# A change to a kernel

A Trainium2 kernel in raw Bass. Each change is traced through the code before it is run; then its result is given, and at the end why.

## The inputs

From the reference program:

~~~python
D_MODEL = 2048
BATCH = 1
SEQ = 256
DEPTH = 2
EXPAND = 2
D_INNER = EXPAND * D_MODEL
CONV_K = 4
EPS = 1e-6
LRU_WIDTH = D_INNER // 2
LRU_BLOCKS = 16
LRU_BLOCK = LRU_WIDTH // LRU_BLOCKS
LRU_C = 8.0
MLSTM_WIDTH = D_INNER - LRU_WIDTH
MLSTM_HEADS = 4
MLSTM_DV = MLSTM_WIDTH // MLSTM_HEADS
MLSTM_DQK = MLSTM_DV // 2
MLSTM_CHUNK = 64
MLSTM_GATE_IN = MLSTM_HEADS * (2 * MLSTM_DQK + MLSTM_DV)
EVEN_IN = LRU_WIDTH + MLSTM_WIDTH + D_INNER
SSD_HEADDIM = 64
SSD_HEADS = D_INNER // SSD_HEADDIM
SSD_GROUPS = 8
SSD_HPG = SSD_HEADS // SSD_GROUPS
SSD_STATE = 128
SSD_CHUNK = 128
SSD_CONV_DIM = D_INNER + 2 * SSD_GROUPS * SSD_STATE
SSD_IN = D_INNER + SSD_CONV_DIM + SSD_HEADS
N_EVEN = (DEPTH + 1) // 2
N_ODD = DEPTH // 2
DEPTH_2 = 1
D_SSM = 1024
SSM_GROUP = 16
N_SSM_GROUPS = D_SSM // SSM_GROUP
SSM_STATE = 64
SSM_DT_MIN = 1e-3
SSM_DT_MAX = 1e-1
GLA_HEADS = 4
GLA_DK = 128
GLA_DV = 256
GLA_GATE_RANK = 16
GLA_GATE_NORM = 16.0
GLA_CHUNK = 32
DIFF_HEADS = 4
def setup_inputs(seed=0):
    out = dict(first_inputs(seed))
    for name, value in second_inputs(seed + 1).items():
        if name != "x":
            out[name + "_2"] = value
    return out
def setup_inputs(seed=0):
    import zlib
    import numpy as np
    out = dict(_drawn_inputs(seed))
    spreads = {}
    factors = {'e_lru_ba': 8.0, 'e_lru_bx': 6.327, 'diff_lam_q1_2': 3.238}
    for name, (base, spread) in spreads.items():
        noise = np.random.default_rng([zlib.crc32(name.encode()), seed]).standard_normal(out[name].shape)
        drawn = base * np.exp(spread * noise) if base else spread * noise
        out[name] = __import__('jax').numpy.asarray(drawn.astype(out[name].dtype))
    for name, factor in factors.items():
        out[name] = (out[name] * factor).astype(out[name].dtype)
    return out
~~~

## The kernel

This version passes the check below. Parts that the changes do not touch are left out, as marked.

~~~python
from collections import namedtuple
from contextlib import ExitStack
import numpy as np
from concourse import mybir
F32 = mybir.dt.float32
F32R = mybir.dt.float32r
ACT = mybir.ActivationFunctionType
ALU = mybir.AluOpType
AX = mybir.AxisListType.X
MUL, ADD, SUB, MAX, MIN = ALU.mult, ALU.add, ALU.subtract, ALU.max, ALU.min
UB = 8
NB = 7
# ... lines 13 to 39 left out
Tile = namedtuple("Tile", "kind args w c width x form")
Part = namedtuple("Part", "tile ks first last")
Go = namedtuple("Go", "chain args")
End = namedtuple("End", "chain args")
Now = namedtuple("Now", "step args")
# ... lines 45 to 52 stand in the diff
    return Tile(kind, args, w, c, width, x, form)
def whole(t, kt):
    return Part(t, list(range(kt)), True, True)
GATES = [(n, 0) for n in range(6)] + [(n, 1) for n in range(6)] + [(n, c) for n in range(6, 16) for c in range(2)]
SLOT = {g: i % 4 for i, g in enumerate(GATES)}
def gb(n):
    return whole(tile("gb", (n,), "gla_w_br_2", 128 * n, "gos"), 8)
def db(n):
    return whole(tile("db", (n,), "diff_w_br_2", 128 * n, "dos"), 8)
def plan():
    p = []
    first = [tile("xm", (0, j), "e_w_in", 2048 + 128 * j) for j in range(4)]
    p.append(Now("norm0", (0,)))
    for k in range(16):
        if k < 15:
            p.append(Now("norm0", (k + 1,)))
        if k == 15:
            p.append(Now("consts", ()))
            p.append(Now("nend", (0,)))
        for t in first:
            p.append(Part(t, [k], k == 0, k == 15))
    for h in range(5):
# ... lines 75 to 77 left out
        if h > 0:
            g = h - 1
            if h == 4:
                p.append(End("xm", (3, 3)))
# ... lines 82 to 89 left out
    p += [End("q", (3, 1)), End("k", (3, 1))] + [End("v", (3, j)) for j in range(4)] + [End("o", (3, 3))]
    p.append(Go("gates", ()))
    for j in range(16):
        p.append(whole(tile("z", (j,), "e_w_in", 6144 + 128 * j), 16))
    p += [End("z", (15,)), End("gates", ())]
    p += [Now("lru0", ()), Go("lruc", ()), Go("heads", ())]
    for q in range(9):
        if q < 8:
            p.append(whole(tile("xl", (2 * q,), "e_w_in", 128 * (2 * q)), 16))
        if q:
# ... lines 100 to 102 left out
            p.append(Go("tail", (q - 1,)))
        if q < 8:
# ... lines 105 to 107 left out
            if q:
                p.append(End("tail", (q - 1,)))
    p += [End("heads", ()), Now("x1", ())]
    p += out_proj("eo", "e_w_out", list(range(16, 32)) + list(range(14)), [14, 15], "ys1", [End("tail", (7,))])
    p.append(Now("st1", ()))
    dt = tile("dt", (), "o_w_in", 10240, width=64)
    p += [Part(dt, list(range(15)), True, False), Now("nend", (1,)), Part(dt, [15], False, True), Go("dts", ())]
    for g in range(8):
# ... lines 116 to 118 left out
        if g == 0:
            p.append(End("dts", ()))
        if g == 7:
            p.append(Now("x2", ()))
        for j in range(4):
            p.append(whole(tile("zs", (g, j), "o_w_in", 512 * g + 128 * j), 16))
            if j == 0:
# ... lines 126 to 140 stand in the diff
            p.append(Go("dec", (h,)))
        if h % 2 == 0:
            p.append(whole(tile("gv", (h // 2,), "w_in_2", 2048 + 512 * (h // 2), form="t", width=512), 16))
        p.append(whole(tile("gq", (h,), "w_in_2", 1024 + 128 * h), 16))
        p.append(whole(tile("gk", (h,), "w_in_2", 1536 + 128 * h), 16))
        for j in range(2):
            p.append(whole(tile("gr", (h, j), "w_in_2", 3072 + 256 * h + 128 * j), 16))
        if h == 0:
            p += [End("decs", ()), Go("dec", (0,))]
        p.append(End("dec", (h,)))
        if h > 1:
            p.append(End("gla", (h - 2,)))
        p.append(Go("gla", (h,)))
    p.append(Go("lam", ()))
    for h in range(4):
        if h % 2 == 0:
            p.append(whole(tile("dv", (h // 2,), "w_in_2", 6160 + 512 * (h // 2), form="t", width=512), 16))
        for j in range(2):
            p.append(whole(tile("dq", (h, j), "w_in_2", 4112 + 256 * h + 128 * j), 16))
        for j in range(2):
            p.append(whole(tile("dq", (h, 2 + j), "w_in_2", 5136 + 256 * h + 128 * j), 16))
        if h == 0:
            p += [End("gla", (2,)), End("lam", ()), Now("dbl", ())]
        elif h == 1:
            p.append(End("gla", (3,)))
        else:
            p.append(End("diff", (h - 2,)))
        p.append(Go("diff", (h,)))
    for n, c in GATES:
        p.append(whole(tile("g12", (n, c), "w_in_2", 7184 + 2048 * (c + 1) + 128 * n), 16))
        if (n, c) == (5, 0):
            p += [gb(4), gb(5), End("diff", (2,)), End("diff", (3,))]
        elif (n, c) in ((1, 0), (3, 0)):
            p += [gb(n - 1), gb(n)]
        elif (n, c) in ((1, 1), (3, 1), (5, 1)):
            p += [db(n - 1), db(n)]
        elif n > 5 and n % 2 and c:
            p += [gb(n - 1), gb(n), db(n - 1), db(n)]
    for n in range(16):
# ... lines 180 to 188 stand in the diff
    for i in range(43):
        if i:
            p.append(whole(tile("up", (i, 0), "ffn_w_up_2", 128 * i, form="w"), 16))
        p.append(whole(tile("up", (i, 1), "ffn_w_up_2", 5504 + 128 * i, form="w"), 16))
    dn = [tile("dn", (n,), "ffn_w_down_2", 128 * n, "hs", form="w") for n in range(16)]
    p += [Part(dn[n], list(range(42)), True, False) for n in range(2)] + [End("up", (42, 1))]
    p += [Part(dn[n], [42], False, True) for n in range(2)] + [whole(dn[n], 43) for n in range(2, 16)]
    p += [End("dn", (15,)), Now("last", ())]
    return p
def out_proj(kind, w, early, late, x, between):
    t = [tile(kind, (n,), w, 128 * n, x, form="w") for n in range(16)]
    p = [Part(t[n], early, True, False) for n in range(4)] + between
    p += [Part(t[n], late, False, True) for n in range(4)]
    p += [Part(t[n], early + late, True, True) for n in range(4, 16)]
    return p
# ... lines 204 to 216 left out
NUNITS = -(-len(ORDER) // UB)
assert len(ORDER) % UB == 0
# ... lines 219 to 257 left out
class Lane:
    def __init__(self, e, sem, marks):
        self.e, self.sem, self.n, self.marks, self.met = e, sem, 0, marks, {}
    def one(self, *names):
        self.n += 1
        for name in names:
            self.marks[name] = (self.sem, self.n)
        return self.sem, 1
    def note(self, name):
        self.marks[name] = (self.sem, self.n)
# ... lines 268 to 270 left out
    def wait_ge(self, sem, n):
        if self.met.get(sem.name, 0) < n:
            self.met[sem.name] = n
            self.e.wait_ge(sem, n)
# ... lines 275 to 279 left out
class Map:
    def __init__(self, nc, base, end):
        self.nc, self.at, self.end = nc, base, end
    def __call__(self, name, cols, dt=F32, rows=128):
        t = self.nc.alloc_sbuf_tensor_at(name, [rows, cols], dt, offset=self.at)
        self.at += (cols * 4 + 31) // 32 * 32
        assert self.at <= self.end, (name, self.at, self.end)
        return t[:, :]
def v3(ap, a):
    return ap.rearrange("p (a b) -> p a b", a=a)
def flat(ap):
    return ap.rearrange("p a b -> p (a b)")
def build(nc, args, out, scratch, sums):
    ctx = ExitStack()
    with ctx:
# ... lines 295 to 316 left out
        m = Map(nc, w1 + 5120, end)
        X0 = v3(m("X0", 16 * 256), 16)
        m = Map(nc, R0, end)
# ... lines 320 to 322 left out
        m = Map(nc, w1, end)
# ... lines 324 to 327 left out
        m = Map(nc, w1, end)
# ... lines 329 to 332 left out
        m = Map(nc, top_at, end)
        RC = m("RC", 512, rows=4)
        AT = m("AT", 8)
        m = Map(nc, w1, end)
# ... lines 337 to 346 left out
        m = Map(nc, m.at, top_at)
# ... lines 348 to 352 left out
        SPT = [m(f"SPt{i}", 16) for i in range(3)]
        m = Map(nc, XT, end)
        m.at += 2048
# ... lines 356 to 361 stand in the diff
        CSX, DTR = ZB[0:64, 0, :], ZB[0:64, 1, :]
        XDT = v3(m("XDT", 1024), 2)
        CBm = m("CBm", 384)
# ... lines 365 to 369 left out
        m = Map(nc, XT + 2048, end)
# ... lines 371 to 375 left out
        m = Map(nc, R0, end)
        GOS = v3(m("GOS", 8 * 512, F32R), 8)
        r1 = m.at
        m = Map(nc, R0 + 4096, r1)
        GX, GY, CUM = m("GX", 1024), m("GY", 1024), m("CUM", 1024)
        m = Map(nc, r1, end)
        PSM = v3(m("PSM", 16 * 256), 16)
        DOS = v3(m("DOS", 8 * 512, F32R), 8)
        r2 = m.at
        MS = v3(Map(nc, R0, end)("MS", 16 * 512, F32R), 16)
# ... lines 386 to 397 stand in the diff
        BX = [v3(m(f"BX{i}", 512), 2) for i in range(2)]
        BS = [v3(m(f"BS{i}", 512), 2) for i in range(2)]
        PT = m("PT", 256)
# ... lines 401 to 409 stand in the diff
        GR = [v3(m(f"GR{i}", 512), 2) for i in range(2)]
        GVT = [v3(m("GVT0", 1024), 2), v3(DBI, 2)]
        GE1s = [m("GE10", 256), GE11]
# ... lines 413 to 420 left out
        MAG = P1[2]
        OB = v3(m("OB", 512), 2)
        m = Map(nc, r1, r2)
# ... lines 424 to 428 left out
        DST, LQ, DNW = P1[0][:, 0:16], P1[0][:, 16:24], P1[0][:, 24:26]
        SG = DQ0
        VB = v3(flat(DVT0), 4)
        m = Map(nc, R0, XT)
# ... lines 433 to 440 left out
        raw_in = [sem(f"raw_in{i}") for i in range(NB)]
        csb_in = [sem(f"csb_in{i}") for i in range(NCSB)]
        loads = ["cst", "cv", "cs", "wif", "x1", "st1", "x2", "st2", "b1", "b2", "c1", "c2", "wg", "db", "x3"]
# ... lines 444 to 450 stand in the diff
            return marks[name if name in marks else name[0]] if counted else (sp_none, 0)
        def bank(*user):
            return PS[where[user]] if counted else PS[0]
# ... lines 454 to 459 left out
            return FW[:, k:k + 1] if L == 2 else cv(["e_norm", "o_norm", "", "norm_ffn"][L], k)
        ident, ones = cs("ident"), cs("ones")
        LAYER = {"e_w_in": 0, "o_w_in": 1, "w_in_2": 2, "ffn_w_up_2": 3}
# ... lines 463 to 478 stand in the diff
                where[user] = b
                return PS[b]
            def mm(dst, l, r, start=True, stop=True):
                return pe.e.matmul(dst, l, r, start=start, stop=stop, skip_group_check=True)
            def moving(t, k):
# ... lines 484 to 486 left out
                if t.x == "xc":
                    pe.wait_ge(*at("xc", t.args[0]))
                    return XCS[t.args[0] % 2][:, k, :]
                if t.x == "xm":
                    pe.wait_ge(*at("xmr", t.args[0]))
                    return XMS[t.args[0] % 2][:, k, :]
                if t.x == "lru":
                    pe.wait_ge(*at("xll", t.args[0]))
                    return YS1[:, t.args[0], :]
# ... lines 496 to 498 left out
                if t.x == "ys2":
                    pe.wait_ge(*at("y2", k // 4))
# ... lines 501 to 552 left out
            def nend(L):
                pe.wait_ge(*at("cs"))
                pe.wait_ge(*at("sq", L, 15))
                mm(take("side", "nsum", L)[:, 0:256], ones, RSB).then_inc(*pe.one(("nsum", L)))
                if L == 2:
                    pe.wait_ge(*at("sq1", L, 15))
                    mm(take("side", "nsum1", L)[:, 0:256], ones, RS1).then_inc(*pe.one(("nsum1", L)))
# ... lines 560 to 595 left out
            def heads(s):
                h, s = divmod(s, 16)
                Q, K, VT = QKV[h]
                if s == 0:
                    b0 = take("side", "at0", h)
                    pe.wait_ge(*at("rc"))
                    mm(b0, ident[0:4, h:h + 1].to_broadcast([4, 128]), RC).then_inc(*pe.one(("at0", h)))
# ... lines 603 to 607 left out
                    mm(b1[:, 256:384], K[:, 1, 128:256], Q[:, 1, 128:256], False, True).then_inc(*pe.one(("at1", h)))
# ... lines 609 to 633 left out
            def ssd(g, s):
# ... lines 635 to 666 left out
            def rst():
                b = take("side", "rst")
                pe.wait_ge(*at("rs", 2))
                mm(b[:, 0:1], RSB[0:1, 0:128], ones[0:1, 0:1])
                mm(b[:, 1:2], RSB[0:1, 128:256], ones[0:1, 0:1]).then_inc(*pe.one(("rst0",)))
            def ring3():
                rings.update(main=[0, 1, 2], side=[3, 4, 5, 6], y=[7])
            def ring4():
                rings.update(main=[0, 1, 2, 3], side=[4, 5, 6, 7], y=[])
            def s5(s):
                for m, r in s5_pairs(s):
                    ft = m // 2
                    pair = [(n, slice(32 * (n % 4), 32 * (n % 4) + 32)) for n in (2 * m, 2 * m + 1)]
                    if r == 0:
# ... lines 681 to 687 left out
                        x.then_inc(*pe.one(("bu", 2 * m), ("bu", 2 * m + 1)))
                    if r == 10:
# ... lines 690 to 693 left out
                        pe.wait_ge(*at("cc"))
# ... lines 695 to 698 left out
            def decs(s):
                if s == 3:
                    pe.wait_ge(*at("wg"))
                    pe.wait_ge(*at("alr"))
                    for i in range(2):
                        b = take("side", "dec", i)
                        mm(b[:, 0:256], WG[:, 256 * i:256 * i + 128], ALR)
                        mm(b[:, 256:512], WG[:, 256 * i + 128:256 * i + 256], ALR).then_inc(*pe.one(("dec", i)))
            def gla(h, s):
                hv, v_, GE1 = h % 2, GVT[h // 2], GE1s[h % 2]
                if s == 3:
# ... lines 710 to 716 left out
                    i.then_inc(*pe.one(("gs", h)))
# ... lines 718 to 725 left out
                if s == 12:
# ... lines 727 to 736 left out
                    i.then_inc(*pe.one(("go", h)))
                if s == 18:
                    kept.discard(holder_of("go", h))
                if s == 16:
# ... lines 741 to 743 left out
                    mm(b[:, 0:256], ones, SQ[:, 0, 256:512], False, True).then_inc(*pe.one(("gn", h)))
            def lam(s):
                if s == 2:
                    b = take("side", "lam")
                    pe.wait_ge(*at("lq"))
                    mm(b[:, 0:2], ones, LQ[:, 0:2]).then_inc(*pe.one(("lam",)))
            def diff(h, s):
# ... lines 751 to 763 left out
                if s == 9:
# ... lines 765 to 772 left out
                    i.then_inc(*pe.one(("do", h)))
                if s == 15:
                    kept.discard(holder_of("do", h))
                if s == 13:
# ... lines 777 to 779 left out
                    mm(b[:, 0:256], ones, SQ[:, 0, 256:512], False, True).then_inc(*pe.one(("dnm", h)))
            def last():
                pe.wait_ge(*at("sq", 4, 15))
                mm(take("side", "nsum", 4)[:, 0:256], ones, RSB).then_inc(*pe.one(("nsum", 4)))
# ... lines 784 to 787 left out
        def scalar(e):
# ... lines 789 to 801 left out
            def square(key, n, acc, slot, x, scale=1.0):
                if n == 0:
                    fn(acc, x, ACT.Square, (*key, 0), scale=scale)
                else:
                    if n > 2:
                        act.wait_ge(*at(key[0][:-1], key[1], n - 2))
# ... lines 808 to 816 left out
            def project(L, kind, n):
                act.wait_ge(*at("xa", L, n))
# ... lines 819 to 963 left out
            def ssd(g, s):
# ... lines 965 to 974 left out
                if s == 13:
                    act.wait_ge(*at("yz", g))
                    for w in range(2):
                        fn(SQ[:, w, :], flat(YB[:, 2 * w:2 * w + 2, :]), ACT.Square, ("ysqr", g))
# ... lines 979 to 983 left out
                    fn(YS2[:, 4 * g:4 * g + 4, 0:256], YB, ACT.Copy, ("y2h", g))
            def oo(n, s):
                project(2, "oo", n)
# ... lines 987 to 993 stand in the diff
                    fn(mag, mag, ACT.Exp, ("smg",))
                if s == 2:
                    act.wait_ge(*at("sth"))
                    fn(s1, th, ACT.Sin)
                    fn(c1, th, ACT.Sin, ("ssin",), scale=0.5)
            def gv(n, s):
                act.wait_ge(*at("tile", "gv", n))
                act.wait_ge(*at("rst"))
                fn(GVT[n][:, 0, :], bank("gv", n), ACT.Copy, ("free", "gv", n), scale=RST[:, 0:1])
                fn(GVT[n][:, 1, :], bank("gv", n, "b"), ACT.Copy, ("gvt", n), ("free", "gv", n, "b"), scale=RST[:, 1:2])
            def dv(n, s):
                act.wait_ge(*at("tile", "dv", n))
                fn(DVT[n][:, 0, :], bank("dv", n), ACT.Copy, ("free", "dv", n), scale=RST[:, 0:1])
                fn(DVT[n][:, 1, :], bank("dv", n, "b"), ACT.Copy, ("dvt", n), ("free", "dv", n, "b"), scale=RST[:, 1:2])
            def decs(s):
                if s == 4:
                    for h in range(4):
                        act.wait_ge(*at("dec", h // 2))
                        fn(GX[:, 256 * h:256 * h + 256], bank("dec", h // 2)[:, 256 * (h % 2):256 * (h % 2) + 256],
                           ACT.Identity, ("free", "dec", h // 2), bias=cv("gla_b", h))
# ... lines 1014 to 1018 left out
            def dec(h, s):
                GE1, DL, cum = GE1s[h % 2], DLs[h % 2], CUM[:, 256 * h:256 * h + 256]
                if s == 5:
                    act.wait_ge(*at("dcum", h))
                    if h > 1:
                        act.wait_ge(*at("go", h - 2))
                    if h:
                        act.wait_ge(*at("gs", h - 1))
# ... lines 1027 to 1030 left out
                    fn(DL.unsqueeze(2), lastc, ACT.Exp, ("decd", h), scale=1.0 / 16)
            def gla(h, s):
# ... lines 1033 to 1035 left out
                if s == 4:
                    act.wait_ge(*at("gs", h))
                    if h:
                        act.wait_ge(*at("kv", h - 1, 3))
                    b = bank("gs", h)
# ... lines 1041 to 1043 left out
                rms_tail(h, s - 13, "go", "gn", GOS, OB, "g")
            def rms_tail(h, s, bo, bn, OS, ob, key):
                if s == 0:
                    act.wait_ge(*at(bo, h))
                    fn(SQ[:, 0, :], bank(bo, h), ACT.Square, (key + "sqr", h))
                if s == 4:
                    act.wait_ge(*at(bn, h))
                    rsqrt(RS4, bank(bn, h)[:, 0:256], 256, (key + "rs", h), ("free", bn, h))
                if s == 5:
                    act.wait_ge(*at(key + "ob", h))
                    fn(OS[:, 2 * h:2 * h + 2, 0:256], ob, ACT.Copy, (key + "osh", h))
            def lam(s):
                if s == 3:
                    act.wait_ge(*at("lam"))
                    fn(LQ[:, 2:4], bank("lam")[:, 0:2], ACT.Exp, ("lexp",), ("free", "lam"))
            def diff(h, s):
# ... lines 1060 to 1066 left out
                if s == 7:
                    act.wait_ge(*at("dw", h))
                    if h:
                        act.wait_ge(*at("do", h - 1))
                    fn(WT, bank("dw", h)[:, 0:384], ACT.Copy, ("wt", h), ("free", "dw", h))
                rms_tail(h, s - 10, "do", "dnm", DOS, OBD, "d")
            def s5(s):
                for m, r in s5_pairs(s):
                    if r in (1, 2):
# ... lines 1076 to 1090 stand in the diff
                fn(SG[:, SLOT[n, c], :], SG[:, SLOT[n, c], :], ACT.Sigmoid, ("sg", n, c))
            def g0(n, s):
                act.wait_ge(*at("g0r", n))
                sl = SG[:, 2 * (n % 2), :]
                fn(sl, sl, ACT.Sigmoid, ("g0s", n))
            def gg(n, s):
                act.wait_ge(*at("tile", "gg", n))
                act.wait_ge(*(at("ggm", n - 2) if n > 1 else at("ydn", 15)))
                fn(SG[:, 2 * (n % 2) + 1, :], bank("gg", n)[:, 0:256], ACT.Sigmoid, ("ggs", n), ("free", "gg", n))
            def gl(n, s):
# ... lines 1101 to 1103 left out
            def wo(n, s):
                project(3, "wo", n)
# ... lines 1106 to 1124 left out
            def dn(n, s):
                act.wait_ge(*at("xd", n))
                square(("sqr", 4), n, RSB, 0, X[:, n, :])
# ... lines 1128 to 1138 left out
        def vector(e):
# ... lines 1140 to 1177 left out
            def evac(dst, L, *id_, more=(), rows=slice(0, 128)):
                dve.wait_ge(*at("tile", *id_))
                dve.wait_ge(*at("rs", L))
# ... lines 1181 to 1307 left out
            def heads(s):
# ... lines 1309 to 1316 left out
                if s == 3:
                    dve.wait_ge(*at("ebe", h))
                    dve.wait_ge(*at("at1", h))
# ... lines 1320 to 1340 left out
            def project(L, kind, n, load):
                dve.wait_ge(*at("tile", kind, n))
                dve.wait_ge(*at(load))
# ... lines 1344 to 1383 left out
            def ssd(g, s):
                XS_ = XV[g % 2][:, 2:6, :]
                if s == 0:
# ... lines 1387 to 1389 left out
                    for t in range(2):
                        dve.wait_ge(*at("xt", g, t))
                        d = DTT[:, 64 * t + 8 * g:64 * t + 8 * g + 8].unsqueeze(2).to_broadcast([128, 8, 64])
# ... lines 1393 to 1400 left out
                if s == 12:
# ... lines 1402 to 1404 left out
                    for n in range(2):
                        b = bank("yb", g, n)
                        for j in range(2):
                            q_ = 2 * n + j
                            stt(YB[:, q_, :], XS_[:, q_, :], cv("d_skip", 4 * g + q_), b[:, 256 * j:256 * j + 256],
                                MUL, ADD, ("free", "yb", g, n))
                    dve.wait_ge(*at("zsd_", g))
                    tt(YB, YB, ZB, MUL, ("yz", g))
# ... lines 1413 to 1416 left out
                if s == 20:
                    dve.wait_ge(*at("y2h", g))
                    rest(YS2[:, 4 * g:4 * g + 4, :], YB, ("y2", g))
            def oo(n, s):
                project(2, "oo", n, "x2")
            def nend2():
# ... lines 1423 to 1427 left out
                dve.wait_ge(*at("rs2"))
                tt(RSB, RSB, RS1, MUL, ("rs", 2))
            def rst():
# ... lines 1431 to 1436 stand in the diff
                lr, dt, mag, th, r, s1, c1, den, fr_, fi_ = P1
                li = cv("a_im", 0, 32)
                if s == 0:
# ... lines 1440 to 1445 left out
                if s == 1:
                    ts(c1, r, -6.28125, None, MUL, None)
                    tt(th, th, c1, ADD)
# ... lines 1449 to 1451 left out
                if s == 3:
                    dve.wait_ge(*at("ssin"))
                    tt(c1, c1, c1, MUL)
                    ts(c1, c1, -2.0, 1.0, MUL, ADD)
                    copy(PW[:, 0, 0, :], c1)
                    copy(PW[:, 1, 0, :], s1)
                if s in (3, 4):
                    for l in ((1, 2, 3), (4, 5, 6, 7))[s - 3]:
                        c_, s_ = PW[:, 0, l - 1, :], PW[:, 1, l - 1, :]
                        tt(den, s_, s_, MUL)
                        tt(fr_, c_, c_, MUL)
                        tt(PW[:, 0, l, :], fr_, den, SUB)
                        stt(PW[:, 1, l, :], s_, 2.0, c_, MUL, MUL, ("pw",))
                if s == 5:
                    dve.wait_ge(*at("smg"))
                    tt(fr_, mag, c1, MUL)
                    ts(fr_, fr_, -1.0, None, ADD, None)
                    tt(fi_, mag, s1, MUL)
                    tt(c1, lr, lr, MUL)
                    tt(den, li, li, MUL)
                    tt(den, den, c1, ADD)
                    recip(den, den)
                    tt(c1, fr_, lr, MUL)
                    tt(s1, fi_, li, MUL)
                    tt(r, c1, s1, ADD)
                    tt(c1, fi_, lr, MUL)
                    tt(s1, fr_, li, MUL)
# ... lines 1479 to 1497 stand in the diff
            def gq(h, s):
                evac(GQ[h % 2], 2, "gq", h, more=[("gqd", h)])
            def gk(h, s):
                evac(GK[h % 2], 2, "gk", h, more=[("gkd", h)])
            def gr(h, j, s):
                evac(GR[h % 2][:, j, :], 2, "gr", h, j, more=[("grd", h, j)])
            def decs(s):
# ... lines 1505 to 1511 left out
            def dec(h, s):
                if s == 4:
                    if h:
                        dve.wait_ge(*at("gs", h - 1))
                    c3 = CUM[:, 256 * h:256 * h + 256].rearrange("p (a b) -> p a b", a=8)
                    tt(GE3.rearrange("p (a b) -> p a b", a=8), c3[:, :, 31:32].to_broadcast([128, 8, 32]), c3, SUB,
                       ("dcum", h))
            def gla(h, s):
# ... lines 1520 to 1525 left out
                if s == 5:
                    dve.wait_ge(*at("ktm", h))
                    if h:
                        dve.wait_ge(*at("go", h - 1))
                    tt(SC, v3(bank("gs", h)[:, 256:512], 2), cs("gmask").unsqueeze(1).to_broadcast([128, 2, 128]), MUL,
                       ("free", "gs", h))
# ... lines 1532 to 1543 left out
            def rms_tail(h, s, bo, w, OS, ob, by, key):
                if s == 5:
                    dve.wait_ge(*at(key + "rs", h))
# ... lines 1547 to 1550 left out
                    if by is not None:
                        dve.wait_ge(*at(key + "rs", h))
                        tt(ob, ob, by, MUL, (key + "ob", h))
                if s == 6:
                    dve.wait_ge(*at(key + "osh", h))
                    rest(OS[:, 2 * h:2 * h + 2, :], ob, (key + "os", h))
            def lam(s):
# ... lines 1558 to 1565 left out
            def dq(h, j, s):
# ... lines 1567 to 1569 left out
            def diff(h, s):
                if s == 1:
                    bias = DBI[:, 256 * h:256 * h + 256]
                    dve.wait_ge(*at("db"))
# ... lines 1574 to 1589 left out
                rms_tail(h, s - 10, "do", lambda j: DNW[:, j:j + 1], DOS, OBD, None, "d")
            def s5(s):
                for m, r in s5_pairs(s):
                    n = 2 * m + {2: 0, 3: 1, 4: 0, 5: 1, 7: 0, 8: 1}.get(r, 0)
                    x, y = BX[n % 2], BS[n % 2]
                    c2 = TB[:, m % 2, 0, n % 2, :].unsqueeze(1).to_broadcast([128, 2, 256])
                    if r in (2, 3):
                        dve.wait_ge(*at("bx", n))
                        dve.wait_ge(*at("tb", m))
                        tt(x, x, c2, MUL)
                    if r in (4, 5):
                        dve.wait_ge(*at("bsm", n))
                        tt(x, x, y, ADD)
                        mg = MAG[:, n:n + 1].to_broadcast([128, 256])
                        for c in range(2):
                            scan(y[:, c, :], mg, x[:, c, :], 0.0, MUL, ADD, ("scn", n))
                    if r in (7, 8):
                        dve.wait_ge(*at("bss", n))
                        tt(y, y, c2, MUL, ("hhc", n))
                        tt(y[:, 0, :], y[:, 0, :], x[:, 0, :], SUB)
                        tt(y[:, 1, :], y[:, 1, :], x[:, 1, :], ADD, ("hh", n))
                    if r == 12 and m % 2:
                        ft = m // 2
# ... lines 1613 to 1619 stand in the diff
                if n == 0 and c == 0:
                    dve.wait_ge(*at("ds", 2, 1))
                evac(SG[:, SLOT[n, c], :], 2, "g12", n, c, more=[("sgr", n, c)])
            def gb(n, s):
                dve.wait_ge(*at("tile", "gb", n))
                dve.wait_ge(*at("sg", n, 0))
                if n == 4:
                    dve.wait_ge(*at("do", 3))
                tt(PSM[:, n, :], bank("gb", n)[:, 0:256], SG[:, SLOT[n, 0], :], MUL, ("free", "gb", n))
            def db(n, s):
                if n == 0:
                    dve.wait_ge(*at("do", 1))
                dve.wait_ge(*at("tile", "db", n))
                dve.wait_ge(*at("sg", n, 1))
                tt(VB[:, n % 2, :], bank("db", n)[:, 0:256], SG[:, SLOT[n, 1], :], MUL, ("free", "db", n))
                tt(PSM[:, n, :], PSM[:, n, :], VB[:, n % 2, :], ADD, ("ydn", n))
            def g0(n, s):
                evac(SG[:, 2 * (n % 2), :], 2, "g0", n, more=[("g0r", n)])
            def gg(n, s):
# ... lines 1639 to 1642 left out
            def gl(n, s):
                if s == 0:
                    dve.wait_ge(*at("tile", "gl", n))
                    if n > 1:
                        dve.wait_ge(*at("msh", n - 2))
                    tt(VB[:, n % 2, :], bank("gl", n)[:, 0:256], SG[:, 2 * (n % 2), :], MUL, ("free", "gl", n))
# ... lines 1649 to 1652 left out
            def wo(n, s):
                project(3, "wo", n, "x3")
            def ffn0():
                dve.wait_ge(*at("rs", 3))
# ... lines 1657 to 1682 left out
            def last():
                dve.wait_ge(*at("rs", 4))
# ... lines 1685 to 1695 left out
        def gpsimd(e):
# ... lines 1697 to 1716 left out
            def heads(s):
                h, s = divmod(s, 16)
# ... lines 1719 to 1721 left out
            def ssd(g, s):
# ... lines 1723 to 1725 left out
            def rotate(tb, n, l, tiles, *names):
                d = 1 << l
                c, s_ = [PW[:, i, l, tiles].unsqueeze(2).to_broadcast([128, n, d]) for i in range(2)]
# ... lines 1729 to 1733 left out
                tt(tb[:, 1, :, y], tb[:, 0, :, x], s_, MUL)
                tt(t, tb[:, 1, :, x], c, MUL)
                tt(tb[:, 1, :, y], tb[:, 1, :, y], t, ADD, *names)
# ... lines 1737 to 1747 stand in the diff
                        if m > 1:
                            pool.wait_ge(*at("hhc", 2 * m - 3))
                        pool.wait_ge(*pool.last)
                        pool.e.tensor_copy(tb[:, :, :, 0:16], PB[:, :, 2 * m:2 * m + 2, :]).then_inc(*pool.one())
                    rotate(tb, 2, {0: 4, 1: 5, 2: 6, 4: 7}[r], slice(2 * m, 2 * m + 2), ("tb", m))
                for m, r in s5_pairs(s):
                    n = 2 * m + {2: 0, 3: 1, 5: 0, 6: 1}.get(r, 0)
                    x, y = BX[n % 2], BS[n % 2]
                    ss = TB[:, m % 2, 1, n % 2, :]
                    if r in (2, 3):
                        pool.wait_ge(*at("bx", n))
                        tt(y, y, ss.unsqueeze(1).to_broadcast([128, 2, 256]), MUL, ("bsm", n))
# ... lines 1760 to 1763 left out
            walk(lambda t, k, a, b: None, lambda u: None, {
                "norm0": lambda k: squares(0, k), "eo": lambda n, s: squares(1, n), "oo": lambda n, s: squares(2, n),
                "wo": lambda n, s: squares(3, n), "dn": lambda n, s: squares(4, n), "heads": heads, "ssd": ssd,
                "s5": s5})
        def sync(e):
            sp = Lane(e, sp_none, marks)
            def load(dst, src, name):
                sp.e.dma_start(dst, src).then_inc(dma_in[name], 16)
            def raw(w):
                if w < NUNITS:
                    sp.e.dma_start(RAW[:, w % NB, :], args["w"][w]).then_inc(raw_in[w % NB], 16)
            def unit(u):
                if u:
                    sp.wait_ge(*at("used", u - 1))
                    raw(u - 1 + NB)
            def x0(q):
                load(X0[:, 4 * q:4 * q + 4, :], args["x"][:, 4 * q:4 * q + 4, :], f"x0{q}")
            def x1():
                sp.wait_ge(*at("ysh", 3))
                load(X, args["x"], "x1")
            def st1():
                sp.wait_ge(*at("xa", 1, 15))
                load(scratch, X, "st1")
            def csb(h):
                if h < 64:
                    sp.e.dma_start(CSB[h % NCSB], sums[h:h + 1, :].to_broadcast([128, 256])).then_inc(csb_in[h % NCSB], 16)
            def dts(s):
                if s == 4:
                    sp.wait_ge(*at("csx"))
                    load(sums, CSX, "cst")
                if s == 7:
                    sp.wait_ge(*at("cst"))
                    sp.wait_ge(*at("st1"))
                    for h in range(NCSB):
                        csb(h)
            def ssd(g, s):
                if 1 <= s <= 8:
                    e_ = s - 1
                    sp.wait_ge(*at("csr", g, e_))
                    csb(8 * g + e_ + NCSB)
            def x2():
                sp.wait_ge(*at("st1"))
                sp.wait_ge(*at("free", "yb", 6, 1))
# ... lines 1807 to 1822 stand in the diff
                load(DBI, args["dbias"], "db")
            def x3():
                sp.wait_ge(*at("zsd"))
                sp.wait_ge(*at("st2"))
                load(X, scratch, "x3")
            def last():
                for i in range(4):
                    sp.wait_ge(*at("fin", i))
                    sp.e.dma_start(out[:, 4 * i:4 * i + 4, :], X[:, 4 * i:4 * i + 4, :]).then_inc(out_done, 16)
                sp.wait_ge(out_done, 64)
            load(CV, args["vec"], "cv")
# ... lines 1834 to 1837 left out
            load(CS, args["shp"], "cs")
# ... lines 1839 to 1845 left out
            load(WIF, args["w_if"], "wif")
            walk(lambda t, k, a, b: None, unit, {
                "x1": x1, "st1": st1, "dts": dts, "ssd": ssd, "x2": x2, "s5l": s5l, "st2": st2, "wg": wg, "dbl": dbl, "x3": x3, "last": last})
# ... lines 1849 to 1852 left out
        block.tensor(tensor)
        block.scalar(scalar)
        block.vector(vector)
# ... lines 1856 to 1862 stand in the diff
    v = np.zeros((128, NVEC), np.float32)
    def put(name, a):
        v[:a.shape[0], VOFF[name]:VOFF[name] + a.shape[1]] = a
    for name, key in [("e_norm", "e_norm"), ("conv_l_w", "e_conv_l_w"), ("conv_l_b", "e_conv_l_b"),
# ... lines 1867 to 1873 left out
        put(name, cols(I[key], 0))
# ... lines 1875 to 1931 left out
_SHAPES = {"x": (128, 16, 256), "vec": (128, NVEC), "shp": (128, NSHP), "dbias": (128, 1024),
           "w_if": (128, 32, 36), "w_gate": (16, 512), "w": (NUNITS, 128, UB * 128),
           "b_re": (128, 8, 128), "b_im": (128, 8, 128), "c_re": (128, 32, 32), "c_im": (128, 32, 32)}
def program(nc):
    args = {n: nc.dram_tensor(f"in_{n}", s, F32, kind="ExternalInput").ap() for n, s in _SHAPES.items()}
    out = nc.dram_tensor("out_0", (128, 16, 256), F32, kind="ExternalOutput").ap()
    scratch = nc.dram_tensor("scratch_0", (128, 16, 256), F32).ap()
# ... lines 1939 to 1949 left out
~~~

## The check

Each version is built for the chip and then run in the instruction-level simulator with its race detector on. The run must end, and the outputs must be finite and agree with the reference within bounds. A version can fail by a data race, a semaphore race, a deadlock, NaN or inf, wrong values, a read of memory that it has not written, or a refusal by the build. The simulator fills memory that was never written with NaN and refuses most reads of bytes that still belong to an earlier tile.

## Change 1, to the kernel above

~~~diff
--- before.py
+++ after.py
@@ -45,8 +45,8 @@
 STEPS = {
     "xm": 2, "q": 3, "k": 3, "v": 3, "o": 1, "gates": 7, "z": 2, "lruc": 3, "xl": 2, "zl": 1, "ra": 1, "ix": 1,
     "tail": 6, "heads": 64, "eo": 1, "dt": 1, "dts": 9, "xv": 1, "zs": 1, "ssd": 21, "oo": 1, "nx": 4,
-    "s5c": 7, "u": 1, "al": 1, "gv": 1, "gq": 1, "gk": 1, "gr": 1, "decs": 9, "dec": 6, "gla": 20, "lam": 5,
-    "dv": 1, "dq": 1, "diff": 17, "g12": 1, "gb": 1, "db": 1, "g0": 1, "gg": 1, "gl": 2, "s5": 178, "wo": 1,
+    "s5c": 8, "u": 1, "al": 1, "gv": 1, "gq": 1, "gk": 1, "gr": 1, "decs": 9, "dec": 6, "gla": 20, "lam": 5,
+    "dv": 1, "dq": 1, "diff": 17, "g12": 1, "gb": 1, "db": 1, "g0": 1, "gg": 1, "gl": 2, "s5": 208, "wo": 1,
     "up": 8, "dn": 1,
 }
 def tile(kind, args, w, c, x="xn", width=128, form="f"):
@@ -126,15 +126,16 @@
                 p.append(Go("ssd", (g,)))
             if j == 1 and g:
                 p.append(End("ssd", (g - 1,)))
-    p += out_proj("oo", "o_w_out", list(range(28)), list(range(28, 32)), "ys2", [End("ssd", (7,))])
+    oo = out_proj("oo", "o_w_out", list(range(28)), list(range(28, 32)), "ys2", [End("ssd", (7,)), Now("s5l", ())])
+    p += oo[:12] + [Now("st2", (0,)), Go("s5c", ())] + oo[12:16] + [Now("st2", (1,))] + oo[16:20] + [Now("st2", (2,))]
+    p += oo[20:]
     u = [tile("u", (j,), "w_in_2", 128 * j) for j in range(8)]
     p += [Part(u[0], list(range(15)), True, False), Now("nend", (2,)), Now("nend2", ()), Part(u[0], [15], False, True)]
-    p += [Now("s5l", ()), Go("nx", ()), Go("s5c", ())]
+    p += [Now("st2", (3,)), Now("wg", ()), Now("ring3", ()), Go("s5", ())]
     for j in range(1, 8):
         if j == 2:
-            p += [End("nx", ()), Now("st2", ()), Now("rst", ())]
+            p.append(Now("rst", ()))
         p.append(whole(u[j], 16))
-    p += [End("s5c", ()), Now("ring3", ()), Now("wg", ()), Go("s5", ())]
     p += [whole(tile("al", (), "w_in_2", 4096, width=16), 16), Go("decs", ())]
     for h in range(4):
         if h:
@@ -180,9 +181,11 @@
         p.append(whole(tile("g0", (n,), "w_in_2", 7184 + 128 * n), 16))
         if n == 0:
             p += [End("s5", ()), Now("x3", ())]
+        if n == 4:
+            p.append(Go("nx", ()))
         p.append(whole(tile("gg", (n,), "ssm_w_glu_2", 2048 + 128 * n, "zs"), 8))
         p.append(whole(tile("gl", (n,), "ssm_w_glu_2", 128 * n, "zs"), 8))
-    p.append(Now("ring4", ()))
+    p += [End("nx", ()), Now("ring4", ())]
     p += out_proj("wo", "w_out_2", list(range(14)), [14, 15], "ms", [])
     up0 = tile("up", (0, 0), "ffn_w_up_2", 0, form="w")
     p += [Part(up0, list(range(15)), True, False), Now("nend", (3,)), Now("ffn0", ()), Part(up0, [15], False, True)]
@@ -356,6 +359,7 @@
         X = v3(m("X", 16 * 256), 16)
         m = Map(nc, R0, end)
         YS2 = v3(m("YS2", 32 * 512, F32R), 32)
+        ys2_end = m.at
         CST = m("CST", 128)
         DTT = m("DTT", 128)
         ZB = v3(m("ZB2", 4 * 256), 4)
@@ -386,12 +390,13 @@
         DQ0 = v3(m("DQ0", 4 * 256), 4)
         DVT0 = v3(m("DVT0", 1024), 2)
         DBI = m("DBI", 1024)
-        P1 = [m(f"P1{i}", 32) for i in range(10)]
-        PW = m("PW", 2 * 8 * 32).rearrange("p (c l a) -> p c l a", c=2, l=8)
         ZS = v3(Map(nc, m.at, end)("ZS", 8 * 512, F32R), 8)
         TB = m("TB", 2 * 2 * 2 * 256).rearrange("p (s c a b) -> p s c a b", s=2, c=2, a=2)
         BR = v3(m("BR", 8 * 128), 8)
         BI = v3(m("BI", 8 * 128), 8)
+        P1 = [m(f"P1{i}", 32) for i in range(10)]
+        PW = m("PW", 2 * 8 * 32).rearrange("p (c l a) -> p c l a", c=2, l=8)
+        c0 = m.at
         CR = v3(m("CR", 32 * 32), 32)
         CI = v3(m("CI", 32 * 32), 32)
         US = v3(m("US", 8 * 256), 8)
@@ -401,9 +406,9 @@
         RS4 = m("RS4", 256)
         GE11 = m("GE11", 256)
         PB = m("PB", 2 * 32 * 16).rearrange("p (c n a) -> p c n a", c=2, n=32)
-        m = Map(nc, r1, r2)
-        CRR, CIR = v3(m("CRR", 1024), 32), v3(m("CIR", 1024), 32)
-        C1, C2 = v3(m("C1", 1024), 32), v3(m("C2", 1024), 32)
+        m = Map(nc, ys2_end, c0)
+        CRR, CIR, C1 = [v3(m(n, 1024), 32) for n in ("CRR", "CIR", "C1")]
+        C2 = flat(US)[:, 0:1024].rearrange("p (a b) -> p a b", a=32)
         m = Map(nc, r1, r2)
         GQ = [m(f"GQ{i}", 256) for i in range(2)]
         GK = [m(f"GK{i}", 256) for i in range(2)]
@@ -444,7 +449,7 @@
         loads += [f"x0{q}" for q in range(4)]
         dma_in = {n: sem(f"in_{n}") for n in loads}
         out_done = sem("out_done")
-        marks = {n: (s, 16) for n, s in dma_in.items()}
+        marks = {n: (s, 64 if n == "st2" else 16) for n, s in dma_in.items()}
         where = {}
         counted = []
         def at(*name):
@@ -463,16 +468,16 @@
         def tensor(e):
             pe = Lane(e, pe_done, marks)
             rings = {"main": [0, 1, 2, 3], "side": [4, 5, 6, 7], "y": []}
-            turn = {"main": 0, "side": 0, "y": 0}
-            holder, kept = {}, set()
-            blk = [0]
+            holder, kept, due = {}, set(), {}
+            blk, taken = [0], [0]
+            hold = {"gs": 2, "at1": 3, "gn": 2, "dnm": 2, "go": 6, "do": 6, "yb": 9}
             gates_n = [0]
             def take(ring, *user):
-                ids = rings[ring]
-                while ids[turn[ring] % len(ids)] in kept:
-                    turn[ring] += 1
-                b = ids[turn[ring] % len(ids)]
-                turn[ring] += 1
+                free = [b for b in rings[ring] if b not in kept]
+                b = min(free, key=lambda b: due.get(b, (-1, b))[ring == "main":])
+                taken[0] += 1
+                n = hold.get(user[0], 1) + (user[0] == "bu" and user[1] % 2)
+                due[b] = (blk[0] // UB + n, taken[0])
                 if b in holder:
                     pe.wait_ge(*at("free", *holder[b]))
                 holder[b] = user
@@ -987,7 +992,7 @@
             def s5c(s):
                 lr, dt, mag, th, r, s1, c1, den, fr_, fi_ = P1
                 if s == 0:
-                    act.wait_ge(*at("tile", "u", 0))
+                    act.wait_ge(*at("y2", 7))
                     fn(dt, cv("log_dt", 0, 32), ACT.Exp, ("sdt",))
                 if s == 1:
                     act.wait_ge(*at("smag"))
@@ -1076,15 +1081,16 @@
                         n = 2 * m + r - 1
                         b, i = bank("bu", n), n % 2
                         act.wait_ge(*at("bu", n))
+                        act.wait_ge(*at("st2"))
                         if n > 1:
                             act.wait_ge(*at("sy", n - 2))
                         fn(BX[i], v3(b, 2), ACT.Copy)
                         fn(BS[i][:, 0, :], b[:, 256:512], ACT.Copy)
                         fn(BS[i][:, 1, :], b[:, 0:256], ACT.Copy, ("bx", n), ("free", "bu", n), scale=-1.0)
-                if s == 173:
+                if s == 203:
                     act.wait_ge(*at("usd", 7))
                     fn(US, US, ACT.Gelu_apprx_tanh, ("gelu",))
-                if s == 175:
+                if s == 205:
                     fn(ZS[:, :, 0:256], US, ACT.Copy, ("zsh",))
             def g12(n, c, s):
                 act.wait_ge(*at("sgr", n, c))
@@ -1431,6 +1437,7 @@
                 dve.wait_ge(*at("rst0"))
                 copy(RST, bank("rst")[:, 0:2], ("rst",), ("free", "rst"))
             def nx(s):
+                dve.wait_ge(*at("x3"))
                 for k in range(4 * s, 4 * s + 4):
                     stt(X[:, k, :], X[:, k, :], cv("final_norm", k), RS1, MUL, MUL, ("nx", s))
             def s5c(s):
@@ -1479,19 +1486,18 @@
                     tt(c1, c1, s1, SUB)
                     tt(fr_, r, den, MUL)
                     tt(fi_, c1, den, MUL)
+                frb, fib = [x.unsqueeze(2).to_broadcast([128, 32, 32]) for x in (fr_, fi_)]
                 if s == 6:
                     dve.wait_ge(*at("c1"))
                     dve.wait_ge(*at("c2"))
-                    frb, fib = [x.unsqueeze(2).to_broadcast([128, 32, 32]) for x in (fr_, fi_)]
                     tt(C1, CRR, frb, MUL)
                     tt(C2, CIR, fib, MUL)
                     tt(CR, C1, C2, SUB)
+                if s == 7:
                     tt(C1, CRR, fib, MUL)
                     tt(C2, CIR, frb, MUL)
                     stt(CI, C1, -1.0, C2, MUL, SUB, ("cc",))
             def u(j, s):
-                if j == 2:
-                    dve.wait_ge(*at("st2"))
                 evac(US[:, j, :], 2, "u", j, more=[("us", j)])
             def al(s):
                 evac(ALR, 2, "al", more=[("alr",)], rows=slice(0, 16))
@@ -1613,7 +1619,7 @@
                         dve.wait_ge(*at("sy", 2 * m + 1))
                         stt(US[:, ft, :], US[:, ft, :], cv("ssm_d", ft), bank("sy", ft)[:, 0:256], MUL, ADD, ("usd", ft),
                             ("free", "sy", ft))
-                if s == 177:
+                if s == 207:
                     dve.wait_ge(*at("zsh"))
                     rest(ZS, US, ("zsd",))
             def g12(n, c, s):
@@ -1737,11 +1743,13 @@
             def s5(s):
                 if s == 0:
                     pool.wait_ge(*at("pw"))
+                    pool.wait_ge(*at("st2"))
+                    pool.wait_ge(*at("rs", 2))
                     fill(PB[:, 0, :, 0:1], 1.0)
                     fill(PB[:, 1, :, 0:1], 0.0)
                 if s < 4:
                     rotate(PB, 32, s, slice(0, 32))
-                m, r = divmod(s - 4, 10)
+                m, r = divmod(s - 4, 12)
                 if s >= 4 and m < 16 and r in (0, 1, 2, 4):
                     tb = TB[:, m % 2]
                     if r == 0:
@@ -1807,16 +1815,17 @@
                 sp.wait_ge(*at("xvc", 7))
                 load(X, scratch, "x2")
             def s5l():
+                sp.wait_ge(*at("yz", 7))
+                load(CRR, args["c_re"], "c1")
+                load(CIR, args["c_im"], "c2")
+            def st2(q):
+                sp.wait_ge(*at("xa", 2, 4 * q + 3))
+                load(scratch[:, 4 * q:4 * q + 4, :], X[:, 4 * q:4 * q + 4, :], "st2")
+            def wg():
                 sp.wait_ge(*at("rs", 2))
+                sp.wait_ge(*at("cc"))
                 load(BR, args["b_re"], "b1")
                 load(BI, args["b_im"], "b2")
-                load(CRR, args["c_re"], "c1")
-                load(CIR, args["c_im"], "c2")
-            def st2():
-                sp.wait_ge(*at("nx", 3))
-                load(scratch, X, "st2")
-            def wg():
-                sp.wait_ge(*at("cc"))
                 load(WG, args["w_gate"], "wg")
             def dbl():
                 sp.wait_ge(*at("go", 3))
@@ -1856,7 +1865,7 @@
         block.gpsimd(gpsimd)
         block.sync(sync)
 def s5_pairs(s):
-    return [(m, s - 9 - 10 * m) for m in range(16) if 0 <= s - 9 - 10 * m < 13]
+    return [(m, s - 9 - 12 * m) for m in range(16) if 0 <= s - 9 - 12 * m < 13]
 def cols(a, n):
     return np.ascontiguousarray(np.asarray(a, np.float32).reshape(-1, 128).T)
 def vectors(I):
~~~

### Trace

1. The hunks, in order.
 - `STEPS`: `s5c` 7 to 8, `s5` 178 to 208.
 - `plan`: `s5l`, the first three of `st2`'s now four parts and `s5c` move into the `oo` projection, the last part goes after `u[0]`; `ring3`, `wg` and `s5` start before `u[1]`; `nx` moves to n == 4 of the g0 loop.
 - Maps: `ys2_end` is added; `P1`, `PW` move behind `BI`; `CRR`, `CIR`, `C1` move to `ys2_end`; `C2` is a view of `US`.
 - `marks`: `st2` counts 64.
 - `take`: the round-robin pointer `turn` is replaced by a minimum over `due`, for PSUM banks of the rings main, side and y.
 - ACT: `s5c` waits y2 7; `BX` waits `st2`; gelu steps become 203 and 205.
 - DVE: `nx` waits `x3`; `s5c` is split into steps 6 and 7; `u` loses its `st2` wait; 177 becomes 207.
 - Pool: waits on `st2` and `rs 2`; period 12.
 - SP: `s5l`, `st2(q)` and `wg` are rearranged. `s5_pairs` gets period 12.

2. Steps and periods. The last pair is m = 15, r = 12, at s = 9 + 180 + 12 = 201. `usd 7` is emitted there, and gelu at 203, copy at 205 and rest at 207 follow, below 208. Pool's rotations for m begin at 4 + 12m, and the DVE use of `tb` is at 9 + 12m + 2, the same distance as before. `s5` now starts ahead of u tiles, and m = 2 comes at s = 33. If a step falls per unit of eight blocks, u[1] is consumed after two units. This closes.

3. `out_proj` slices. The list has 4 early parts, 2 between, 4 late parts and 12 whole tiles, 22 in all. `oo[:12]` ends after tile 5, `oo[12:16]` after 9, `oo[16:20]` after 13. `st2(0)` waits xa 2,3; `st2(1)` xa 2,7; `st2(2)` xa 2,11; `st2(3)`, after u[0], xa 2,15. Each waits for a tile before its place in the plan, so SP does not hold back weights that the waited tile needs.

4. The `st2` semaphore. Four DMAs of 16 each give 64, and `marks` gives 64 for every waiter. The Trainium skill's DMA page warns that two DMAs in flight on one semaphore can satisfy an intermediate count early. Nobody waits on 16, 32 or 48; the only value waited for is the full 64. Closed by `64 if n == "st2" else 16`.

5. Layout, in bytes from R0. `GOS` ends at 16384 = r1, `PSM` at 32768, `DOS` at 49152 = r2. `DQ0`, `DVT0`, `DBI` end at 61440. `TB` ends at 69632, `BR` 73728, `BI` 77824, `P1` 79104, `PW` 81152 = c0, `CR` 85248, `CI` 89344, `US` 97536. `YS2` ends at 65536. `CRR` takes 65536 to 69632, `CIR` to 73728, `C1` to 77824, below c0 and touching `P1` exactly. `ZS` takes 61440 to 77824, over `TB`, `BR` and `BI` as before. `BR` and `BI` land on `CIR` and `C1`, and `wg` waits `cc` first. Closed by `sp.wait_ge(*at("cc"))`.

6. `CRR` and `CIR` land on `CST`, `DTT`, `ZB` and part of `XDT`. `s5l` waits yz 7, the printed last read of `ZB`, and the `yb` sums that use earlier operands precede it. Does any other ssd buffer stay live there? `C1`, `P1` and `PW` are written through `s5c`, whose ACT start waits y2 7, the end of ssd's printed work. Nothing printed contradicts it.

7. Does `C2` in `US` touch `X`? `X` starts at XT + 2048, and the definition of XT is left out. The removed wait on `st2` at j == 2 would matter only if `US[2]` to `US[7]` meet `X`. The new waits guard `BX` and `PB`, so an overlap with `US` cannot be shown. This stays open, with no verdict.

8. `nx` after reload. `x3` brings `X` back; DVE waits it, scales in place, and `End("nx")` stands before the `wo` projection, which runs on the same DVE lane. `RS1` must last until then. No printed line breaks it.

9. `take`, at the start. `due` is empty. The key is `due.get(b, (-1, b))[ring == "main":]`; for main the slice is `[1:]`, so an unused bank b has key `(b,)`, while a used one has `(taken,)`.
 - First main take: keys (0,), (1,), (2,), (3,). Bank 0 is chosen, `taken[0]` becomes 1, and `due[0]` ends in 1.
 - Second main take: bank 0 has (1,), bank 1 has (1,), banks 2 and 3 have (2,) and (3,). `min` returns the first of equal keys in list order, and `free` lists bank 0 first. Bank 0 is chosen again.
 Bank 0 is then in `holder`, so `pe.wait_ge(*at("free", *holder[b]))` is issued.

10. Who holds bank 0, and can it be freed? The plan starts `for t in first: p.append(Part(t, [k], k == 0, k == 15))` for four xm tiles. At k = 0 all four open, and none ends before k = 15. The second take belongs to xm (0, 1); it waits for the freeing of xm (0, 0). That freeing follows the evacuation, which waits the tile's last matmul, at k = 15, behind this wait on PE's own queue. The old pointer gave banks 0, 1, 2, 3 in turn, so no such wait arose.

11. Could something else avoid the tie? Three earlier takes would lift `taken` above the bank numbers. At this point only `norm0` steps precede; the printed walk gives `norm0` to Pool as squares, and the first printed side take, `nsum`, is in `nend`, at k == 15. A `kept` entry for bank 0 would also avoid it; the printed discards concern `go` and `do`, and the old rotation needed none for tiles. The tile-opening lines are left out, so this much rests on the printed `take` alone.

12. Side ring: an unused bank has (-1, b), below any used bank, so all four are used first. Once every main bank has been used, the key is the take order, which equals oldest first. The fault is confined to the start.

13. Weighing. The open overlap of `US` and `X` comes late and cannot be shown. The bank tie comes at the second tile of the kernel, on every schedule: PE waits for a bank whose freeing needs PE's later matmuls. The forecast is a hang, with doubt only over the hidden tile-opening lines.

Verdict before the run: it deadlocks (chance of passing: 27 in 100).

### Result

The version deadlocked.

~~~text
DeadlockException: Deadlock detected!
simulate(): machine quiescent with 42 timeline(s) still parked — deadlock:
  core 0 I-209: parked on SemWait { wait: SyncWait { sync_type: semaphore, id: 101, ant_name: Some("dve_done"), wait_mode: sem_ge_imm, wait_value: Some(33), wait_reg: None }, receive_overhead_ns: 29 }
  core 0 I-22499: parked on SemWait { wait: SyncWait { sync_type: semaphore, id: 100, ant_name: Some("pe_done"), wait_mode: sem_ge_imm, wait_value: Some(1), wait_reg: None }, receive_overhead_ns: 8 }
~~~

## Trying a fix

Step 9 found it: the key of an unused main bank ties with `taken`. I-209 is likely PE's wait for the bank's release, `dve_done` 33; I-22499 needs `pe_done` 1, which PE stops short of. An unused bank's second entry must be below every count.

~~~diff
--- before.py
+++ after.py
@@ -475,5 +475,5 @@
             def take(ring, *user):
                 free = [b for b in rings[ring] if b not in kept]
-                b = min(free, key=lambda b: due.get(b, (-1, b))[ring == "main":])
+                b = min(free, key=lambda b: due.get(b, (-1, b - 8))[ring == "main":])
                 taken[0] += 1
                 n = hold.get(user[0], 1) + (user[0] == "bu" and user[1] % 2)
~~~

Unused banks now carry -8 to -1 as second entry, below every `taken`, so the four xm tiles get banks 0 to 3 and later main takes go oldest first. The side order of unused banks is unchanged, and no space or count moves. What remains is what the hang hid: the side order by `due`, the earlier start of `s5`, and the unseen distance between `US` and `X`. These make a pass likely, not sure. Chance of passing: 77 in 100.

The patched version passed the check.

The passing run confirms that separating unused banks from used ones removes the hang; the patched version was not run on a chip. The patch cures the fault and gives up no overlap and no part of the change. That I-209 is PE's wait stays a guess, marked likely. The side order, the early `s5` and the closeness of `US` and `X` passed with it, but no run tested those hunks alone.

## Why change 1 failed

The rule comes from the code: a wait on an in-order queue cannot be met by work queued behind it, so a bank choice must not return to a bank whose release needs matmuls queued behind the wait. Here four xm tiles are open at once on four main banks, so each needs a bank of its own. Before the change the `turn` pointer ensured that.

A chip would hang too (not run): the Trainium skill's overview says each engine has its own instruction stream and they synchronize only through semaphores.

The trace in hindsight. Steps 9 and 10 decided it, and they hold. Step 11's aside that a `kept` entry for bank 0 would avoid the tie covers only that take: with bank 0 kept from the second take on, bank 1 would store order 2 and tie with bank 2 at the third. Step 11 rested on left-out tile-opening lines; the result bears it out. The overlap of `US` and `X` left open in step 7 and the buffer reuse of step 6 raised no failure in the patched version, which keeps those lines; that holds for the simulator only. No second fault showed.

To carry over. When a bank allocator's round-robin is replaced by a minimum over keys, run the first takes by hand and check that no take returns to a bank whose release needs work queued behind that take's wait, above all where several accumulations open before one closes. While a never-used bank is left, it is enough, though not required, that such a bank sorts below every used one after any slicing of the key.
